# A change to a kernel

A Trainium2 kernel in Tile. Each change is traced through the code before it is run; then its result is given, and at the end why.

## The inputs

From the reference program:

~~~python
D_MODEL = 1024
BATCH = 1
SEQ = 1024
DEPTH = 1
M_HEADS = 4
M_V_DIM = 128
M_QK_DIM = 64
M_CHUNK = 64
A_HEADS = 8
A_HEAD_DIM = 64
WINDOWS = (128, 512, 2048)
DILATIONS = (1, 4, 16)
ROT_DIM = A_HEAD_DIM // 4
ROPE_THETA = 500000.0
MIX_WIDTH = M_HEADS * M_V_DIM + A_HEADS * A_HEAD_DIM
IN_SPLITS = (M_HEADS * M_QK_DIM, M_HEADS * M_QK_DIM, M_HEADS * M_V_DIM, M_HEADS * M_V_DIM,
             4 * M_HEADS, A_HEADS * A_HEAD_DIM, A_HEADS * A_HEAD_DIM, A_HEADS * A_HEAD_DIM)
IN_COLS = sum(IN_SPLITS)
D_FF = 2816
N_MOD = 9
HALF_STEP = 0.5
EPS = 1e-6
NEG_INF = -1e30
DEPTH_2 = 2
HEAD_DIM = 64
ATTN_W = D_MODEL // 2
N_Q_HEADS = ATTN_W // HEAD_DIM
N_KV_HEADS = N_Q_HEADS // 4
GQA_GROUP = N_Q_HEADS // N_KV_HEADS
KV_W = N_KV_HEADS * HEAD_DIM
CONV_W = D_MODEL // 4
CONV_HEADS = CONV_W // HEAD_DIM
CONV_K = 3
FFT_W = D_MODEL // 4
FFT_GROUP_DIM = 64
FFT_GROUPS = FFT_W // FFT_GROUP_DIM
MIX_W = ATTN_W + CONV_W + FFT_W
IN_W = sum(IN_SIZES)
GRID_W = 64
def setup_inputs(seed=0):
    out = dict(first_inputs(seed))
    for name, value in second_inputs(seed + 1).items():
        if name != "x":
            out[name + "_2"] = value
    return out
def setup_inputs(seed=0):
    import zlib
    import numpy as np
    out = dict(_drawn_inputs(seed))
    spreads = {}
    factors = {'g_ffn1': 8.0,
     'g_mix': 7.952,
     'g_q': 8.0,
     'g_k': 8.0,
     'g_mh': 51.436,
     'g_ffn2': 8.0,
     'g_final': 2.763,
     'b_ada_2': 8.0,
     'q_gain_2': 8.0,
     'k_gain_2': 8.0,
     'ln_b_2': 3.898}
    for name, (base, spread) in spreads.items():
        noise = np.random.default_rng([zlib.crc32(name.encode()), seed]).standard_normal(out[name].shape)
        drawn = base * np.exp(spread * noise) if base else spread * noise
        out[name] = __import__('jax').numpy.asarray(drawn.astype(out[name].dtype))
    for name, factor in factors.items():
        out[name] = (out[name] * factor).astype(out[name].dtype)
    return out
~~~

## The kernel

This version passes the check below. Parts that the changes do not touch are left out, as marked.

~~~python
import math
from contextlib import ExitStack
import numpy as np
import concourse.bass as bass
import concourse.tile as tile
from concourse import mybir
from concourse._compat import with_exitstack
F32 = mybir.dt.float32
F32R = mybir.dt.float32r
BF = mybir.dt.bfloat16
AF = mybir.ActivationFunctionType
OP = mybir.AluOpType
# ... lines 13 to 15 left out
P = 128
T = 1024
HT = 512
# ... lines 19 to 25 left out
NEG = -1.0e30
# ... lines 27 to 32 left out
    at = 0
# ... lines 34 to 42 left out
        self.live, self.side = [], []
    def step(self):
        self.live = [g for g in self.live if next(g, self) is not self]
# ... lines 46 to 50 left out
    def go(self, g, parts=1):
# ... lines 52 to 104 left out
class Stream:
    def __init__(self, it, rate):
        self.it, self.rate, self.due, self.held = iter(it), rate, 0.0, None
    def feed(self, pipe):
        self.due = min(self.due + self.rate, 1 + self.rate)
        while self.due >= 1:
            g = self.held or next(self.it, None)
            self.held = None
            if g is None:
# ... lines 114 to 121 left out
    def items(self):
        if self.held:
            yield self.held
        yield from self.it
class Weights:
    def __init__(self, b, views, dve=False):
        self.b, self.views, self.dve = b, views, dve
        self.load = b.fetch_w
# ... lines 130 to 133 left out
    def split(self, n):
        while len(self.w) < min(n, len(self.views)):
            self.fetch(len(self.w) + 1)
            i = len(self.w)
            self.w.append(self.b.split_w(self.stg[i], self.dve))
            self.stg[i] = None
    def begin(self, n=1):
        self.fetch(n + 2)
        self.split(n)
    def get(self, i, ahead=1):
        self.split(i + 1)
        if ahead:
            self.fetch(i + 3 + ahead)
            self.split(i + 1 + ahead)
        return self.w[i]
class Build:
    NU = 43
# ... lines 151 to 157 stand in the diff
        self.PS = ctx.enter_context(tc.tile_pool(name="pp", bufs=1, space=PSUM))
        self.D = ctx.enter_context(tc.tile_pool(name="dr", bufs=1, space=DRAM))
        self.epoch = None
        self.epoch_ins = []
        self.preload = None
        self.pipe = Pipe()
        self.ready = set()
    def U(self, dt=F32, shape=(P, T), name="u"):
        return self.S.tile(list(shape), dt, name=name, tag="u", bufs=self.NU)
    def pair(self, name="pair"):
        return self.U(F32R, (P, 2, HT), name)
    def half(self, dt=F32, name="hf"):
        return self.S.tile([P, HT], dt, name=name, tag="hf", bufs=self.NH)
    def small(self, shape, dt=F32, name="small", bufs=1):
        return self.S.tile(list(shape), dt, name=name, tag=name, bufs=bufs)
    def ps(self, shape=(P, HT), dt=F32):
        return self.PS.tile(list(shape), dt, name="ps", tag="ps", bufs=8)
    def dram(self, shape, name):
        return self.D.tile(list(shape), F32, name=name, tag=name, bufs=1)
    def use_set(self, name):
# ... lines 178 to 182 left out
        if self.preload is not None and not self.epoch_ins:
# ... lines 184 to 188 left out
    def act(self, out, in_, func, **kw):
        self.use_set(SILU if func == AF.Silu else EXPLOG)
        i = self.nc.scalar.activation(out, in_, func, **kw)
        self._after(i.ins, self.preload)
        self.epoch_ins.append(i.ins)
    def copy(self, out, in_, scale=1.0):
        self.nc.scalar.activation(out, in_, AF.Copy, scale=scale)
    def recip(self, out, in_):
        self.act(out, in_, AF.Ln)
        self.act(out, out, AF.Exp, scale=-1.0)
    def sigmoid(self, out, in_):
        self.act(out, in_, AF.Exp, scale=-1.0)
        self.act(out, out, AF.Ln, bias=1.0)
        self.act(out, out, AF.Exp, scale=-1.0)
    def rsqrt(self, out, in_, scale, eps_col):
        self.act(out, in_, AF.Ln, bias=self.eps[:, eps_col:eps_col + 1], scale=scale)
        self.act(out, out, AF.Exp, scale=-0.5)
    def split(self, src, hi, lo, dve=False):
        if dve:
            self.nc.vector.tensor_copy(hi, src)
        else:
            self.copy(hi, src)
        self.nc.vector.tensor_tensor(lo, src, hi.bitcast(F32), OP.subtract)
# ... lines 212 to 214 left out
    def load(self, dst, src):
        self.nc.sync.dma_start(dst.bitcast(F32) if dst.dtype == F32R else dst, src)
# ... lines 217 to 224 left out
        at = 0
# ... lines 226 to 232 left out
    def split_w(self, s, dve=False):
        hi = self.U(F32R, s.shape, "wh")
        lo = self.U(F32R, s.shape, "wl")
        self.split(s, hi, lo, dve)
# ... lines 237 to 240 left out
    def gemm(self, ps, w, col, H, h, parts=1, ks=None):
        n = len(H)
        mm = self.nc.tensor.matmul
        for k in ks or range(n):
# ... lines 245 to 249 left out
            if k < n - 1 and (k + 1) * parts % n == 0:
                yield
    def new_h(self, n=NK):
        return [[None, None] for _ in range(n)]
    def whole(self, H, h):
        return lambda: (id(H), h) in self.ready
    def consts(self):
        nc, a = self.nc, self.a
        self.idr = self.small([P, P], F32R, name="ident")
        self.ident = self.idr.bitcast(F32)
        f = self.half(name="identf")
        nc.sync.dma_start(f[:, :P], a["c_ident"])
        nc.vector.tensor_copy(self.idr, f[:, :P])
        self.vec = self.small([P, NVEC], name="vec")
        nc.sync.dma_start(self.vec, a["vec"])
# ... lines 265 to 274 stand in the diff
        self.zeror = self.small([P, P], F32R, name="zeror")
        nc.vector.memset(self.zeror.bitcast(F32), 0.0)
        self.alt = self.small([P, 2], F32R, name="alt")
        alt = self.small([P, 2], name="altf")
        nc.sync.dma_start(alt, a["c_alt"])
        nc.vector.tensor_copy(self.alt, alt)
        self.mod = self.small([P, 72], name="mod")
        self.mod2 = self.small([P, 48], name="mod2")
        self.coef = self.small([P, 64], name="coef")
    def v(self, name, i=None):
        at, n = VEC[name]
        return self.vec[:, at:at + n] if i is None else self.vec[:, at + i:at + i + 1]
    def load_x(self, h):
        nc = self.nc
        x = self.a["x"].rearrange("o (t p) f -> p (o t) f", p=P)
        if h == 0:
            self.X = [self.U(name="x") for _ in range(NK)]
        xin, r = [self.U(name="xin") for _ in range(4)], self.small([P, 4], name="rx", bufs=2)
# ... lines 293 to 295 left out
        sq, diag, rstd = self.U(name="sq"), self.half(name="diag"), self.half(name="rstd")
# ... lines 297 to 303 left out
        self.rsqrt(r, r, 1.0 / T, 0)
# ... lines 305 to 308 left out
        self.copy(rstd, self.total(diag))
        yield rstd
    def ada_start(self, w, c, bias, out, c0):
        mm = self.nc.tensor.matmul
        ts = []
        for q in range(4):
            ts.append(self.U(F32, (P, 2, 512), "adaw"))
            self.load(ts[q], w[c0 // HT][:, 2 * q:2 * q + 2])
        yield
        ps, f, row = self.ps(), c0 // P, self.half(name="adarow")
# ... lines 319 to 322 left out
        ps = self.ps()
        for j in range(4):
            mm(ps[:, 2 * j:2 * j + 2], row[0:1, j * P:(j + 1) * P], self.ones[0:1, 0:2], start=True, stop=True)
        self.nc.vector.tensor_tensor(out[:, f:f + 4], ps[:, 0:8:2], bias[:, f:f + 4], OP.add)
    def norm_start(self, X, r, a, s, H):
        ts = [self.half(name="xhat") for _ in range(NK)]
# ... lines 329 to 331 left out
        for i in range(2):
            for k in range(4 * i, 4 * i + 4):
                H[k][0] = p = self.pair("H")
                ak, sk = a[:, k:k + 1], s[:, k:k + 1]
                self.nc.scalar.activation(p[:, 0], ts[k], AF.Identity, bias=sk, scale=ak)
                t = self.half(name="t")
# ... lines 338 to 340 left out
    def ada(self, w, c, bias, out, c0, row=None, ahead=False, late=0):
        nc = self.nc
        def load(q):
            t = self.U(F32, (P, 2, 512), "adaw")
            self.load(t, w[c0 // HT][:, 2 * q:2 * q + 2])
            return t
# ... lines 347 to 349 left out
        acc = self.half(name="adacc")
# ... lines 351 to 360 left out
        if row is not None:
            b = self.half(name="brow")
            self.load(b[0:1], row[1])
            for _ in range(late):
                yield
            ps = self.total(acc)
# ... lines 367 to 370 left out
        for _ in range(late):
            yield
        ps = self.ps([P, 4, P])
        for j in range(4):
            nc.tensor.transpose(ps[:, j], acc[:, j * P:(j + 1) * P], self.ident)
        for _ in range(late):
            yield
        f = c0 // P
        nc.vector.tensor_reduce(out[:, f:f + 4], ps, AX.X, OP.add)
        nc.vector.tensor_tensor(out[:, f:f + 4], out[:, f:f + 4], bias[:, f:f + 4], OP.add)
    def add_sq(self, acc, x, first):
        if first:
            self.nc.scalar.activation(acc, x, AF.Square)
        else:
# ... lines 385 to 390 stand in the diff
        return ps
    def modulate(self, t, s, H, k, h):
        H[k][h] = p = self.pair("H")
        self.nc.scalar.activation(p[:, 0], t, AF.Identity, bias=s)
        self.nc.vector.scalar_tensor_tensor(p[:, 1], t, s, p[:, 0].bitcast(F32), OP.add, OP.subtract)
# ... lines 396 to 405 stand in the diff
            self.modulate(t, s[:, k:k + 1], H, k, h)
            if k in (1, 4):
                yield
        self.ready.add((id(H), h))
    def combine(self, H, B):
# ... lines 411 to 414 left out
        for k in range(4):
            x = {}
            for n, i, h in (("11", k, 0), ("12", k, 1), ("22", 4 + k, 1), ("21", 4 + k, 0)):
                x[n] = self.half(name="hs")
# ... lines 419 to 422 left out
            t = {n: self.half(name="ht") for n in ("t1", "t2", "t3", "t4")}
# ... lines 424 to 427 left out
            for n in ("t2", "t1", "t3", "t4"):
                B[n][k] = p = self.pair("T")
                self.split(t[n], p[:, 0], p[:, 1])
# ... lines 431 to 439 left out
    def products(self, pairs, view, B, post, beside, ready):
# ... lines 441 to 450 left out
        def sums(n):
            for d, (name, a, b, op) in self.SUMS.items():
                if (n - d) % 7 == 0 and 0 <= (n - d) // 7 < len(pairs):
                    i = (n - d) // 7
                    Wr[i, name] = t = self.half(name="ws")
                    nc.gpsimd.tensor_tensor(t, Wr[i, a], Wr[i, b], op)
        def prep(n):
            sums(n)
            if 0 <= n < len(seq):
                i, j = seq[n]
                W[n] = p = self.pair("W")
                self.split(Wr[i, self.SEVEN[j][0]], p[:, 0], p[:, 1])
# ... lines 463 to 470 left out
        for n, (i, j) in enumerate(seq):
# ... lines 472 to 486 left out
            if j in (0, 2, 3):
                c = self.half(name="pc")
# ... lines 489 to 493 left out
            else:
                c = self.half(name="pq")
# ... lines 496 to 499 left out
    def ffn(self, H, X, XD, wgu, wdown, gate, fill, done, late, squares=True, begin=False):
# ... lines 501 to 514 left out
        wd.load = lambda i, grp: self.fetch_rows(wdown[i], grp)
# ... lines 516 to 543 left out
        def post(f):
            g0 = yield
            self.act(g0, g0, AF.Silu)
            u1 = yield
            g1 = yield
            self.act(g1, g1, AF.Silu)
# ... lines 550 to 552 left out
            nc.vector.tensor_tensor(g0, g0, u0, OP.mult)
            nc.vector.tensor_tensor(g1, g1, u1, OP.mult)
            yield
            spill(f, 0, g0)
            yield
            spill(f, 1, g1)
# ... lines 559 to 563 left out
        def out(g, m, h, acc=None):
            A = [[act[f, 0], act[f, 1]] for f in groups[g]]
            ps = self.ps()
            yield from self.gemm(ps, wd.get(4 * g + m // 2), (m % 2) * P, A, h)
# ... lines 568 to 570 left out
            if acc is not None:
# ... lines 572 to 592 left out
        for f in range(n - 1):
            pipe.go(gu(f, 1, 0, 4), 8)
            if f == 0:
                pipe.start(sums)
                ws.split(2 * n)
# ... lines 598 to 602 left out
        def beside(i):
# ... lines 604 to 607 left out
            if i == 7 * len(rest) - 1:
                wd.split(1)
# ... lines 610 to 629 left out
        for h in range(2):
            acc = self.half(name="acc") if squares else None
            for m in range(NK):
                pipe.go(out(G - 1, m, h, acc))
                if h and m == 0:
                    late()
            pipe.step()
            pipe.aside(done(h, acc))
# ... lines 638 to 656 stand in the diff
        nc.vector.tensor_tensor(q, q, sh, OP.add)
        yield
        p = self.pair("qk")
        self.split(q, p[:, 0], p[:, 1])
        self.spill_heads(D, m, h, p)
    def keep_post(self, ps, m, h, D):
        t = self.half(name="keep")
# ... lines 664 to 666 left out
    def mixer_proj(self, H):
        nc, a, pipe = self.nc, self.a, self.pipe
        D = self.dr = {}
        for n in ("aq", "ak"):
            D[n] = self.dram([8, P, T], n)
        for n in ("mq", "mk"):
            D[n] = self.dram([4, P, T], n)
        for n in ("mv", "mo", "av"):
            D[n] = self.dram([512, T], n)
        tiles = [("gate", 0, 12)]
        for n, s, c in (("mq", 0, 2), ("mk", 2, 2), ("mv", 4, 4), ("mo", 8, 4)):
            tiles += [(n, m, s + m) for m in range(c)]
        for m in range(4):
            tiles += [(n, m, s + m) for n, s in (("aq", 13), ("ak", 17), ("av", 21))]
        ws = Weights(self, [(a["w_in"][s], NK, P) for _, _, s in tiles])
# ... lines 682 to 684 left out
        cos, sin = self.U(name="cos"), self.U(name="sin")
        gq = self.small([P, 1], name="gq1")
        shuf = [i ^ 8 for i in range(32)]
# ... lines 688 to 694 left out
        def item(i, h, ahead=1, parts=1):
            n, m, _ = tiles[i]
            ps = self.ps()
            yield from self.gemm(ps, ws.get(i, ahead), 0, H, h, parts)
            yield
            if n == "gate":
                nc.scalar.activation(z[:, HALVES[h]], ps, AF.Identity, bias=self.v("gate_bias"))
            elif n in ("mq", "mk"):
                yield from heads_post(ps, n, m, h)
            elif n in ("mv", "av"):
                yield from self.keep_post(ps, m, h, D[n])
            elif n == "mo":
                s = self.half(name="mo")
# ... lines 708 to 712 left out
            else:
                yield from self.qk_post(ps, m, h, gq if n == "aq" else self.v("g_k"), cos, sin, shuf, D[n])
# ... lines 715 to 729 left out
        def second():
            self.load(cos, a["c_cos1"])
            self.load(sin, a["c_sin1"])
            nc.vector.tensor_scalar(gq, self.v("g_q"), 0.125, None, OP.mult)
# ... lines 734 to 738 left out
    def gates(self, z):
# ... lines 740 to 743 left out
        self.act(L, L, AF.Exp, scale=-1.0)
        self.act(L, L, AF.Ln, bias=1.0)
# ... lines 746 to 761 left out
        self.ucol = self.small([P, 8, 8], name="ucol")
# ... lines 763 to 770 left out
        self.act(F, F, AF.Exp, scale=-1.0)
        D = self.dr
        for n, t in (("nM", M), ("gm", F)):
            D[n] = self.dram([8, T], n)
            for d in range(2):
                self.store(D[n][4 * d:4 * d + 4], t[64 * d:64 * d + 4])
    def mlstm_prep(self, heads):
        nc, D = self.nc, self.dr
        ld = self.load
        self.idd = self.small([P, P], F32R, name="idd")
# ... lines 781 to 784 left out
        def load(hd):
            Q1, Q2, K = (self.U(F32R, name=n) for n in ("mQ1", "mQ2", "mK"))
            nc.gpsimd.memset(Q2[64:128].bitcast(F32), 0.0)
            ld(K, D["mk"][hd])
            ld(Q1[0:64], D["mq"][hd, 0:64])
            ld(Q1[64:128], D["mq"][hd, 0:64])
            ld(Q2[0:64], D["mq"][hd, 64:128])
            vt = self.U(name="mvt")
            self.load(vt, D["mv"][hd * P:(hd + 1) * P])
            VH, VL = self.U(F32R, (P, 8, P), name="mVH"), self.U(F32R, (P, 8, P), name="mVL")
            heads[hd] = Q1, Q2, K, vt, VH, VL
            yield
        def values(hd, b):
            vt, VH, VL = heads[hd][3:]
            ps = self.ps([P, 4, P])
            for j in range(4):
                s = (4 * b + j) * P
                nc.tensor.transpose(ps[:, j], vt[:, s:s + P], self.ident)
            yield
            self.split(ps, VH[:, 4 * b:4 * b + 4], VL[:, 4 * b:4 * b + 4])
            if b:
                self.ready.add(("mlstm", hd))
        for hd in range(4):
            yield load(hd)
            for b in range(2):
                yield values(hd, b)
# ... lines 811 to 818 stand in the diff
            for d, c in ((0, HT - 1), (1, HT)):
                r = slice(4 * d, 4 * d + 4)
                self.load(cutn[:, r], D["nM"][r, c:c + 1].rearrange("r c -> c r").to_broadcast([P, 4]))
            for _ in range(4):
                yield
            nc.vector.tensor_scalar(cut, cutn, -1.0, None, OP.mult)
# ... lines 825 to 828 left out
            self.act(kw, kw, AF.Exp)
        def maxima(hd, h, d, st):
            st["nM"], st["gm"] = self.half(name="nM"), self.half(name="gm")
            r = 4 * d + hd
            for t, n in ((st["nM"], "nM"), (st["gm"], "gm")):
                self.load(t, D[n][r:r + 1, HALVES[h]].to_broadcast([P, HT]))
        def add(st, t, cs):
            if "sum" not in st:
                st["sum"] = t
            else:
                nc.gpsimd.tensor_tensor(st["sum"][:, cs], st["sum"][:, cs], t[:, cs], OP.add)
        def state(hd, h, d, st):
            Q1, Q2, K, _, VH, VL = heads[hd]
# ... lines 842 to 846 left out
            ks, kp = self.half(name="mks"), self.pair("mkp")
            for j in range(4):
                nc.scalar.activation(ks[:, j * P:(j + 1) * P], pk[:, j], AF.Copy, scale=kw[:, j, r:r + 1])
            self.split(ks, kp[:, 0], kp[:, 1])
# ... lines 851 to 860 left out
            mm(ps[:, 1], ks[:, 0:P], self.ones, start=True, stop=True)
            yield
            C = self.half(F32R, name="mC")
# ... lines 864 to 867 left out
            w = self.half(name="mw")
            self.act(w, st["nM"], AF.Exp, bias=cut[:, r:r + 1])
# ... lines 870 to 872 left out
            for i in range(2):
                for q in (Q1, Q2):
                    mm(p2[i], C[:, i * P:(i + 1) * P], q[:, HALVES[h]], start=q is Q1, stop=q is Q2)
            yield
            den, st["num"] = self.half(name="mden"), w
# ... lines 878 to 880 left out
        def block(hd, h, d, j, order, st):
            Q1, Q2, K, _, VH, VL = heads[hd]
            nM = st["nM"]
            E = self.half(name="mE")
            jh = j - 4 * h
            c0, c1 = (jh * P, HT) if d == 0 else (0, (jh + 1) * P)
            ps = self.ps()
            sl, tl, cs = slice(j * P, (j + 1) * P), slice(h * HT + c0, h * HT + c1), slice(c0, c1)
            mm(ps[:, cs], K[:, sl], Q1[:, tl], start=True, stop=False)
# ... lines 890 to 901 stand in the diff
            p = self.pair("mS")
            self.copy(p[:, 0, cs], E[:, cs])
            yield
            self.lows(p[:, 1, cs], E[:, cs], p[:, 0, cs])
            add(st, E, cs)
# ... lines 907 to 909 left out
                st["acc"] = self.ps()
            n_ = st["acc"][:, cs]
            mm(n_, VH[:, j], p[:, 0, cs], start=first, stop=False)
            mm(n_, VL[:, j], p[:, 0, cs], start=False, stop=False)
            mm(n_, VH[:, j], p[:, 1, cs], start=False, stop=last)
# ... lines 915 to 920 left out
            d_ = self.total(st["sum"])
            yield
            ad, g = self.half(name="mad"), st["gm"]
# ... lines 924 to 931 left out
                nc.vector.tensor_tensor(x, st["acc"], x, OP.add)
# ... lines 933 to 939 left out
            s = self.half(name="msig")
# ... lines 941 to 943 left out
            ps = self.total(sq)
            yield
            r = sq
            self.rsqrt(r, ps, 1.0 / P, 0)
# ... lines 948 to 952 left out
            self.split(x, p[:, 0], p[:, 1])
# ... lines 954 to 993 left out
    WIN = [min(max(P * i - 64, 0), T - 256) for i in range(8)]
# ... lines 995 to 999 left out
    def cls(r, c):
        return slice(r + 512 * c, min(T, r + 512 * (c + 1)), 4)
    def attn1_prep(self, heads):
        nc, D = self.nc, self.dr
        mm = nc.tensor.matmul
        ld = self.load
        win, strip, cls = self.WIN, self.strip, self.cls
        def load(hd):
            Q1, K1 = self.U(F32R, name="aQ1"), self.U(F32R, name="aK1")
# ... lines 1009 to 1023 stand in the diff
            vl = self.U(F32R, (P, 2, 8, 64), name="aVl")
            heads[hd] = Q1, Q2, K1, K2, self.VN[hd % 2], self.VC[hd % 2], vl, vt
            for _ in range(5):
                yield
            nc.vector.tensor_tensor(Q2[64:128].rearrange("p (i r) -> p i r", r=4),
                                    Q2[64:128].bitcast(F32).rearrange("p (i r) -> p i r", r=4),
                                    mt[64:128].bitcast(F32).rearrange("p (r i) -> p i r", r=4), OP.max)
            self.ready.add(("attn1", hd))
        def values(hd, b):
            vn, vc, vl, vt = heads[hd][4:]
            ps = self.ps([P, 8, 64])
            for j in range(8):
                s = cls(*divmod(j, 2)) if b else slice(j * P, (j + 1) * P)
                nc.tensor.transpose(ps[:, j], vt[0:64, s], self.ident[0:64, 0:64])
            yield
            self.split(ps, (vn, vc)[b][:, :, 0:64], vl[:, b])
# ... lines 1040 to 1046 stand in the diff
                if q < 4:
                    mm(ps[:, e], Q1[:, i * P:(i + 1) * P], K1[:, win[i]:win[i] + 256], start=True, stop=True)
                else:
                    r, c = divmod(i, 2)
                    mm(ps[:, e], Q1[:, cls(r, c)], K1[:, r::4], start=True, stop=True)
            yield
            for e in range(2):
# ... lines 1054 to 1056 left out
                nc.vector.tensor_tensor_reduce(ps[:, e], ps[:, e], msk.bitcast(F32), 1.0, -BIG, OP.add, OP.max,
                                               accum_out=mc[:, col:col + 1])
        def rows(hd):
            yield
            ps = self.ps([P, P])
            nc.tensor.transpose(ps[0:16], scores[hd][2], self.ident)
            yield
            r = self.small([16, P], F32R, name="mrow", bufs=2)
# ... lines 1065 to 1067 left out
        def there(hd):
            return lambda: all((n, hd // 2) in self.ready for n in ("aq", "ak", "av"))
        scores, maxd = {}, {}
        yield there(0)
# ... lines 1072 to 1074 left out
        for hd in range(9):
            if hd < 7:
                if hd > 1:
                    yield lambda: ("attn1 on", hd - 2) in self.ready
                yield there(hd + 1)
                yield load(hd + 1)
            for q in range(8):
                if hd < 8:
                    yield maxima(hd, q)
# ... lines 1084 to 1090 stand in the diff
                        yield lambda: hd - 1 in maxd
                        yield load2(hd - 1)
                    elif q > 5:
                        yield values(hd - 1, q - 6)
            if hd < 8:
                yield rows(hd)
    def attn1(self, YD, Y, heads, beside):
# ... lines 1098 to 1102 left out
        def classes(hd, c, st):
            Q1, Q2, K1, K2, vn, vc, vl = heads[hd][:7]
            E, Eh = exps()
            for b in range(2):
                ps = self.ps([P, 2, 256])
                for e in range(2):
                    r = 2 * b + e
                    mm(ps[:, e], K1[:, cls(r, c)], Q1[:, r::4], start=True, stop=False)
                    mm(ps[:, e], K2[:, cls(r, c)], Q2[:, r::4], start=False, stop=False)
                    mm(ps[:, e], self.idr, self.cadd[:, P - P * c:384 - P * c], start=False, stop=True)
                self.act(E[:, 2 * b:2 * b + 2], ps, AF.Exp)
            yield
            self.copy(Eh, E)
            yield
            El = self.U(F32R, (P, 4, 256), name="aEl")
            self.lows(El, E, Eh, pool=True)
            yield
            if c == 0:
                st["acc"] = [self.ps([P, 2, 256]) for _ in range(2)]
# ... lines 1122 to 1134 left out
        def band(hd, q, st):
            Q1, Q2, K1, K2, vn, vc, vl = heads[hd][:7]
            E, Eh = exps()
            for b in range(2):
                ps = self.ps([P, 2, 256])
                for e in range(2):
                    i = 4 * q + 2 * b + e
                    ks, qs = slice(i * P, (i + 1) * P), slice(win[i], win[i] + 256)
                    mm(ps[:, e], K1[:, ks], Q1[:, qs], start=True, stop=False)
                    mm(ps[:, e], K2[:, ks], Q2[:, qs], start=False, stop=False)
                    mm(ps[:, e], self.idr, self.badd[:, strip(i)], start=False, stop=True)
                self.act(E[:, 2 * b:2 * b + 2], ps, AF.Exp)
            yield
            self.copy(Eh, E)
            yield
            El = self.U(F32R, (P, 4, 256), name="aEl")
            self.lows(El, E, Eh, pool=True)
            yield
            if q == 0:
                st["acc2"] = acc = [self.ps() for _ in range(2)]
# ... lines 1155 to 1196 left out
        for hd in range(8):
# ... lines 1198 to 1241 left out
        def load(h):
            for k in range(3):
                Y[k][h] = self.pair("y")
                self.load(Y[k][h], YD[4 + k, h].rearrange("s p n -> p s n"))
            yield
# ... lines 1247 to 1289 left out
    def moments(self, x):
        nc = self.nc
        b, mv = self.small([P, 2, 6], name="bn", bufs=2), self.small([P, 3], name="mv", bufs=4)
# ... lines 1293 to 1296 left out
    def standard(self, x, out):
        mv = self.moments(x)
        yield
        self.rsqrt(mv[:, 2:3], mv[:, 1:2], 1.0, 1)
        yield
        self.nc.vector.tensor_scalar(out, x, mv[:, 0:1], mv[:, 2:3], OP.subtract, OP.mult)
    def to_features(self, us, a, s, H, h):
        nc = self.nc
        def item(k):
# ... lines 1306 to 1309 left out
            t = self.half(name="ht")
            H[k][h] = p = self.pair("H")
            ps = ps.rearrange("p a b -> p (a b)")
            nc.scalar.activation(t, ps, AF.Identity, bias=s[:, k:k + 1], scale=a[:, k:k + 1])
# ... lines 1314 to 1320 left out
    def from_ffn(self, X, g, XT, a, s, H, h):
        nc = self.nc
        us = {}
        def item(t):
            ps = [self.ps([P, 4, P]) for _ in range(2)]
# ... lines 1326 to 1328 left out
            x, r = self.U(name="xt"), self.small([P, 3], name="rms", bufs=2)
# ... lines 1330 to 1334 left out
            self.rsqrt(r[:, 2:3], r[:, 2:3], 1.0 / T, 0)
# ... lines 1336 to 1340 left out
            yield from self.standard(x, u)
# ... lines 1342 to 1345 left out
        yield from self.to_features(us, a, s, H, h)
    def layer(self, l, H, XT, late, nxt=None):
        nc, a, pipe = self.nc, self.a, self.pipe
        mm = nc.tensor.matmul
        D = self.dr = {}
        D["q"], D["k"] = self.dram([8, P, T], f"q_{l}"), self.dram([2, P, T], f"k_{l}")
        D["v"], D["ga"] = self.dram([P, T], f"v_{l}"), self.dram([512, T], f"ga_{l}")
        YD = D["y"] = self.dram([4, 2, 2, P, HT], f"y2_{l}")
        tiles = {}
# ... lines 1355 to 1366 left out
        cos, sin = self.U(name="cos"), self.U(name="sin")
        self.load(cos, a["c_cos2"])
        self.load(sin, a["c_sin2"])
        gq = self.small([P, 1], name="gq2", bufs=2)
        nc.vector.tensor_scalar(gq, self.v("q_gain_2", l), 0.125, None, OP.mult)
        shuf = [i ^ 16 for i in range(32)]
        fu = [self.U(name="fu") for _ in range(2)]
        G = [self.U(name="fgate") for _ in range(2)]
        conv = {}
        def silu(ps, out):
            s = self.half(name="sil")
            self.sigmoid(s, ps)
            nc.vector.tensor_tensor(out, s, ps, OP.mult)
        def item(i, h, ahead=1, parts=1):
            n, m = (early + rest)[i]
            hs = HALVES[h]
            ps = self.ps()
# ... lines 1384 to 1392 stand in the diff
                self.copy(fu[m][:, hs], ps)
            elif n == "gf":
                silu(ps, G[m][:, hs])
            elif n == "ga":
                s = self.half(name="ga")
# ... lines 1398 to 1404 left out
            elif n == "cc":
                p, o = conv[m]
                nc.vector.tensor_tensor(p[:, hs], ps, o[:, hs], OP.mult)
                if h:
# ... lines 1409 to 1411 left out
                    nc.vector.scalar_tensor_tensor(o[:, 1:], p[:, :T - 1], w[0], o[:, 1:], OP.mult, OP.add)
                    nc.vector.scalar_tensor_tensor(o[:, :T - 1], p[:, 1:], w[2], o[:, :T - 1], OP.mult, OP.add)
# ... lines 1414 to 1418 left out
            else:
                o = conv[m][1][:, hs]
                s = self.half(name="gc")
# ... lines 1422 to 1425 left out
                self.split(o, p[:, 0], p[:, 1])
# ... lines 1427 to 1441 left out
        prep.rate = self.R4
# ... lines 1443 to 1448 left out
        def ahead(j):
# ... lines 1450 to 1452 left out
            wso.split(j - 1)
        us = [{}, {}]
        def tokens(t, early=False):
# ... lines 1456 to 1467 left out
            def residual(c):
                hs = HALVES[c]
                nc.vector.tensor_tensor(z[:, hs], ps[c], g1[:, hs], OP.mult)
# ... lines 1471 to 1517 left out
        g1 = self.row(self.g1[l], "g1")
# ... lines 1519 to 1619 left out
    def attn2_prep(self, l, heads):
        nc, D = self.nc, self.dr
# ... lines 1622 to 1624 left out
        def load_kv(kv):
            K1, K2 = self.U(F32R, name="bK1"), self.U(F32R, name="bK2")
# ... lines 1627 to 1631 left out
            vt = self.U(name="bvt")
# ... lines 1633 to 1643 left out
        def load(hd):
            Q1 = self.U(F32R, name="bQ1")
            ld(Q1, D["q"][hd])
            scores[hd] = Q1, KV[hd // 4], self.small([P, 24], name="bmc", bufs=3)
            yield
# ... lines 1649 to 1656 left out
        def rows(hd):
            mc = scores[hd][2]
# ... lines 1659 to 1668 left out
        def load2(hd):
            Q1, kv, _ = scores[hd]
# ... lines 1671 to 1685 left out
        scores, maxd = {}, {}
        yield from begin(0)
        for hd in range(9):
# ... lines 1689 to 1698 left out
    def attn2(self, l, Y, heads, late, beside):
        nc, D = self.nc, self.dr
        mm = nc.tensor.matmul
        def block(hd, j, st):
            Q1, Q2, K1, K2, vh, vl = heads[hd]
            ks = slice(j * P, (j + 1) * P)
            E, Eh = self.U(name="bE"), self.U(F32R, name="bEh")
# ... lines 1706 to 1717 left out
                st["acc"] = [self.ps(), self.ps()]
# ... lines 1719 to 1746 left out
        for hd in range(8):
# ... lines 1748 to 1760 left out
    def run(self):
        nc, a, pipe = self.nc, self.a, self.pipe
        self.consts()
        cs = self.small([P, 8], name="cs")
# ... lines 1765 to 1779 left out
        self.g1 = [self.dram([1, T], f"g1{l}") for l in range(2)]
# ... lines 1781 to 1821 left out
        for _ in range(2):
# ... lines 1823 to 1834 left out
        for _ in ffn:
# ... lines 1836 to 1845 left out
        prep, rest = self.mlstm_prep(heads), Stream(second(), self.R1)
        for _ in range(3):
# ... lines 1848 to 1850 left out
        prep1 = Stream(self.attn1_prep(heads1), self.R5)
# ... lines 1852 to 1858 left out
        XT = [self.dram([T, T], f"xres{l}") for l in range(2)]
        c1 = [self.small([P, 8], name=f"c1{l}") for l in range(2)]
        H4, H5 = self.new_h(), self.new_h()
        def to_layer(h, acc):
            if h == 0:
                self.gf = self.row(a["g_final"], "gfin")
            yield from self.from_ffn(X, self.gf, XT[0], c1[0], mod2[:, 0:8], H4, h)
        layer1 = self.layer(1, H5, XT[1], lambda: None)
        layer0 = self.layer(0, H4, XT[0], lambda: next(layer1), (XT[1], c1[1], mod2[:, 24:32], H5))
# ... lines 1868 to 1871 left out
        head = Stream(head, self.R3)
        pipe.weave(self.mlstm(YD, heads), Stream(prep, 0.18), rest, prep1, attn, head, drain=False)
        prep1.rate = self.R2
        rest.rate = self.R6
        pipe.weave(attn.items(), rest, prep1, head)
        for _ in out:
# ... lines 1878 to 1883 left out
        for l in range(2):
            nc.vector.tensor_scalar(c1[l], mod2[:, 24 * l + 8:24 * l + 16], 1.0, None, OP.add)
        for _ in ffn:
# ... lines 1887 to 1890 left out
        for _ in layer0:
# ... lines 1892 to 1895 left out
        for _ in layer1:
# ... lines 1897 to 1905 left out
def tables():
    f = np.float32
    out = {}
    pos = np.arange(T, dtype=f)
    d = np.arange(P) % 64
    inv = (500000.0 ** (-2.0 * np.arange(8) / 16)).astype(f)
    ang = (pos[None, :] * inv[d % 8][:, None]).astype(np.float64)
    rot = (d < 16)[:, None]
    out["c_cos1"] = np.where(rot, np.cos(ang), 1.0).astype(f)
    out["c_sin1"] = np.where(rot, np.where((d < 8)[:, None], -np.sin(ang), np.sin(ang)), 0.0).astype(f)
    inv = (f(1.0) / (10000.0 ** (np.arange(0, 32, 2) / 32)).astype(f)).astype(f)
    row, col = np.floor(np.arange(T) / 64).astype(f), (np.arange(T) % 64).astype(f)
    p2 = np.where((d < 32)[:, None], row[None, :], col[None, :]).astype(f)
    ang = (p2 * inv[d % 16][:, None]).astype(f).astype(np.float64)
    out["c_cos2"] = np.cos(ang).astype(f)
    out["c_sin2"] = np.where((d % 32 < 16)[:, None], -np.sin(ang), np.sin(ang)).astype(f)
    n = np.arange(64)
    w = 2 * np.pi * ((n[:, None] * n[None, :]) % 64) / 64
    z = np.zeros((64, 64))
    bd = lambda m: np.block([[m, z], [z, m]])
    out["c_dft64"] = np.concatenate([bd(np.cos(w)), bd(np.sin(w))], axis=1).astype(f)
    n = np.arange(512)
    dft = np.zeros((2, 2, 512, 256))
    for e in range(2):
        w = 2 * np.pi * ((n[:, None] * (2 * n[None, :256] + e)) % T) / T
# ... lines 1931 to 1938 stand in the diff
    n = near.astype(int) + (x % 4 == 0)
    out["c_cadd"] = np.array([NEG, LOG1, LOG2])[n].astype(f)
    return out
def layouts(i):
    out = {}
    f = np.float32
    def cols(v):
        v = np.asarray(v).reshape(-1)
        return np.ascontiguousarray(v.reshape(-1, P).T)
# ... lines 1948 to 1950 left out
    two = lambda v: np.tile(np.asarray(v).reshape(-1, 64), (1, 2)).T
    parts = dict(c=cols(i["c"]), b_ada=cols(i["b_ada"]), g_ffn1=cols(i["g_ffn1"]), g_mix=cols(i["g_mix"]),
                 g_ffn2=cols(i["g_ffn2"]), g_final=cols(i["g_final"]), g_mh=cols(i["g_mh"]),
                 g_q=two(i["g_q"]), g_k=two(i["g_k"]), gate_bias=gb, c_2=cols(i["c_2"]),
                 b_ada_2=cols(i["b_ada_2"]), q_gain_2=two(i["q_gain_2"]), k_gain_2=two(i["k_gain_2"]),
                 conv_w_2=cols(i["conv_w_2"]), ln_g_2=cols(i["ln_g_2"]), ln_b_2=cols(i["ln_b_2"]))
    out["vec"] = np.ascontiguousarray(np.concatenate([parts[n] for n in VEC], axis=1))
    out["c_ident"] = np.eye(P, dtype=f)
    wi = np.asarray(i["w_in"])[0]
    wg = np.zeros((T, P), f)
    for g in range(4):
        wg[:, 32 * g:32 * g + 4] = wi[:, 1536 + 4 * g:1540 + 4 * g]
    out["w_in"] = slabs(np.concatenate([wi[:, :1536], wg, wi[:, 1552:]], axis=1), P)
    for n, c in (("w_ada", HT), ("w_gu1", P), ("w_gu2", P), ("w_down1", 256), ("w_down2", 256), ("w_out", 256)):
        out[n] = slabs(np.asarray(i[n])[0], c)
    for n, c in (("w_ada_2", HT), ("w_in_2", P), ("w_out_2", HT)):
        out[n] = np.stack([slabs(w, c) for w in np.asarray(i[n])])
# ... lines 1968 to 1978 left out
def kernel(**inputs):
    import concourse.bacc as bacc
    from concourse.bass_utils import run_bass_kernel_spmd
# ... lines 1982 to 1986 left out
    a["out"] = nc.dram_tensor("out_0", (1, T, T), F32, kind="ExternalOutput").ap()
# ... lines 1988 to 1991 left out
~~~

## The check

Each version is built for the chip and then run in the instruction-level simulator with its race detector on. The run must end, and the outputs must be finite and agree with the reference within bounds. A version can fail by a data race, a semaphore race, a deadlock, NaN or inf, wrong values, a read of memory that it has not written, or a refusal by the build. The simulator fills memory that was never written with NaN and refuses most reads of bytes that still belong to an earlier tile. Tile gives a tile its slot at its first write; tiles of one tag take their slots in the order in which the code first writes them, while other ready work may be reordered; a deadlock over slots is found when the kernel is built.

## Change 1, to the kernel above

~~~diff
--- before.py
+++ after.py
@@ -151,7 +151,7 @@
     NH = 14
     NA = 4
     NE = 6
-    R1, R2, R3, R4, R5, R6 = 0.5, 2.6, 0.5, 1.3, 0.4, 1.0
+    R1, R2, R3, R4, R5, R6 = 0.42, 2.6, 0.5, 1.3, 0.6, 1.0
     def __init__(self, ctx, tc, a, taps=None, stop=None):
         self.tc, self.nc, self.a, self.taps, self.stop = tc, tc.nc, a, taps or {}, stop
         self.S = ctx.enter_context(tc.tile_pool(name="sb", bufs=1))
@@ -265,10 +265,11 @@
         self.onesr = self.small([P, P], F32R, name="ones")
         self.ones = self.onesr.bitcast(F32)
         nc.vector.memset(self.ones, 1.0)
-        self.bd = self.small([P, P], name="bd")
-        nc.vector.memset(self.bd, 0.0)
-        nc.vector.memset(self.bd[0:64, 0:64], 1.0)
-        nc.vector.memset(self.bd[64:128, 64:128], 1.0)
+        self.bd = self.small([P, P], F32R, name="bd")
+        bd = self.bd.bitcast(F32)
+        nc.vector.memset(bd, 0.0)
+        nc.vector.memset(bd[0:64, 0:64], 1.0)
+        nc.vector.memset(bd[64:128, 64:128], 1.0)
         self.eps = self.small([P, 2], name="eps")
         nc.vector.memset(self.eps[:, 0:1], EPS)
         nc.vector.memset(self.eps[:, 1:2], LN_EPS)
@@ -385,6 +386,15 @@
             sq = self.half(name="sq")
             self.nc.scalar.activation(sq, x, AF.Square)
             self.nc.vector.tensor_tensor(acc, acc, sq, OP.add)
+    def parts(self, x):
+        p = [self.half(F32R, name="sp") for _ in range(2)]
+        self.split(x, *p)
+        return p
+    def total2(self, p, ones):
+        ps = self.ps()
+        for i in range(2):
+            self.nc.tensor.matmul(ps, ones, p[i], start=i == 0, stop=i == 1)
+        return ps
     def total(self, acc):
         ps = self.ps()
         self.nc.tensor.matmul(ps, self.ones, acc, start=True, stop=True)
@@ -396,10 +406,12 @@
     def norm_mod(self, X, a, s, H, h, acc, r=None):
         nc = self.nc
         yield
+        if r is None:
+            p = self.parts(acc)
         yield
         if r is None:
             r = self.half(name="rstd")
-            self.rsqrt(r, self.total(acc), 1.0 / T, 0)
+            self.rsqrt(r, self.total2(p, self.onesr), 1.0 / T, 0)
         for k in range(NK):
             t = self.half(name="nrm")
             nc.vector.scalar_tensor_tensor(t, X[k][:, HALVES[h]], a[:, k:k + 1], r, OP.mult, OP.mult)
@@ -638,19 +650,24 @@
     def spill_heads(self, D, m, h, p):
         for e in range(2):
             self.store(D[2 * m + e].rearrange("(s p) n -> p s n", s=2)[:, :, HALVES[h]], p[64 * e:64 * e + 64])
-    def qk_post(self, ps, m, h, gain, cos, sin, shuf, D):
+    def qk_post(self, ps, m, h, gain, cos, sin, shuf, D, parts=False):
         nc = self.nc
-        q, r, sh = self.half(name="q"), self.half(name="r"), self.half(name="sh")
+        q, r = self.half(name="q"), self.half(name="r")
         self.copy(q, ps)
         nc.scalar.activation(r, ps, AF.Square)
-        yield
-        yield
-        pm = self.ps()
-        nc.tensor.matmul(pm, self.bd, r, start=True, stop=True)
+        p = self.parts(r) if parts else None
+        yield
+        yield
+        if parts:
+            pm = self.total2(p, self.bd)
+        else:
+            pm = self.ps()
+            nc.tensor.matmul(pm, self.bd.bitcast(F32), r, start=True, stop=True)
         yield
         self.rsqrt(r, pm, 1.0 / 64, 0)
         nc.vector.scalar_tensor_tensor(q, q, gain, r, OP.mult, OP.mult)
         yield
+        sh = self.half(name="sh")
         nc.vector.stream_shuffle(sh, q, shuf)
         nc.vector.tensor_tensor(q, q, cos[:, HALVES[h]], OP.mult)
         nc.vector.tensor_tensor(sh, sh, sin[:, HALVES[h]], OP.mult)
@@ -811,8 +828,6 @@
     def mlstm(self, YD, heads):
         nc, D = self.nc, self.dr
         mm = nc.tensor.matmul
-        tri = self.small([P, 2, P], name="tri")
-        self.load(tri, self.a["c_tri"])
         cut, cutn = (self.small([P, 8], name=n) for n in ("mcut", "mcutn"))
         kw = self.small([P, 4, 8], name="mkw")
         def weights():
@@ -890,12 +905,9 @@
             mm(ps[:, cs], K[:, sl], Q2[:, tl], start=False, stop=True)
             u = self.ucol[:, j, 4 * d + hd:4 * d + hd + 1]
             g0, g1 = jh * P, (jh + 1) * P
-            r0, r1 = (g1, c1) if d == 0 else (c0, g0)
-            g = E[:, g0:g1]
-            nc.vector.scalar_tensor_tensor(g, nM[:, g0:g1], u, tri[:, d], OP.add, OP.add)
-            self.act(g, g, AF.Exp)
-            if r1 > r0:
-                self.act(E[:, r0:r1], nM[:, r0:r1], AF.Exp, bias=u)
+            self.act(E[:, cs], nM[:, cs], AF.Exp, bias=u)
+            g, sign = E[:, g0:g1], 1 - 2 * d
+            nc.gpsimd.affine_select(g, g, [[sign, P]], OP.is_ge, 0.0, base=0, channel_multiplier=-sign)
             yield
             first, last = j == order[0], j == order[-1]
             nc.vector.tensor_tensor(E[:, cs], E[:, cs], ps[:, cs], OP.mult)
@@ -1009,15 +1021,16 @@
             ld(Q1, D["aq"][hd])
             ld(K1[0:64], D["ak"][hd, 0:64])
             ld(K1[64:128], D["ak"][hd, 0:64])
-            scores[hd] = Q1, K1, self.small([P, 16], name="amc", bufs=4)
+            vt = self.U(name="avt")
+            self.load(vt[0:64], D["av"][64 * hd:64 * hd + 64])
+            scores[hd] = Q1, K1, self.small([P, 16], name="amc", bufs=4), vt
             yield
         def load2(hd):
-            Q1, K1, _ = scores[hd]
+            Q1, K1, _, vt = scores[hd]
             Q2, K2 = self.U(F32R, name="aQ2"), self.K2[hd % 2]
             ld(Q2[0:64], D["aq"][hd, 0:64])
             ld(K2[0:64], D["ak"][hd, 64:128])
-            vt, mt = self.U(name="avt"), self.U(F32R, name="amt")
-            self.load(vt[0:64], D["av"][64 * hd:64 * hd + 64])
+            mt = self.U(F32R, name="amt")
             for t, i in ((Q2, 0), (mt, 8)):
                 v = maxd[hd][i:i + 8].rearrange("(o a) b -> o (a b)", o=1)
                 self.load(t[64:128], v.to_broadcast([64, T]))
@@ -1040,7 +1053,7 @@
             if b:
                 self.ready.add(("attn1 v", hd))
         def maxima(hd, q):
-            Q1, K1, mc = scores[hd]
+            Q1, K1, mc, _ = scores[hd]
             ps = self.ps([P, 2, 256])
             for e in range(2):
                 i = 2 * (q % 4) + e
@@ -1084,7 +1097,7 @@
                 if hd > 0:
                     if q == 1:
                         if hd == 1:
-                            yield lambda: all(there(i)() for i in range(8))
+                            yield lambda: all(there(i)() for i in range(6))
                             self.attn1_consts()
                         if hd > 2:
                             yield lambda: ("attn1 done", hd - 3) in self.ready
@@ -1384,9 +1397,9 @@
             yield from self.gemm(ps, ws.get(i, ahead), 0, H, h, parts)
             yield
             if n == "q":
-                yield from self.qk_post(ps, m, h, gq, cos, sin, shuf, D["q"])
+                yield from self.qk_post(ps, m, h, gq, cos, sin, shuf, D["q"], True)
             elif n == "k":
-                yield from self.qk_post(ps, m, h, self.v("k_gain_2", l), cos, sin, shuf, D["k"])
+                yield from self.qk_post(ps, m, h, self.v("k_gain_2", l), cos, sin, shuf, D["k"], True)
             elif n == "v":
                 yield from self.keep_post(ps, 0, h, D["v"])
             elif n == "fu":
@@ -1931,8 +1944,6 @@
         dft[e, 0], dft[e, 1] = np.cos(w), -np.sin(w)
     out["c_dft"] = np.stack([[slabs(m, 256)[0] for m in e] for e in dft.astype(f)])
     out["c_alt"] = np.tile(np.where(np.arange(P) % 2, -1.0, 1.0).astype(f)[:, None], (1, 2))
-    x = np.arange(P)[None, :] - np.arange(P)[:, None]
-    out["c_tri"] = np.stack([np.where(x < 0, NEG, 0.0), np.where(x > 0, NEG, 0.0)], axis=1).astype(f)
     x = np.arange(384)[None, :] - P - np.arange(P)[:, None]
     near = np.abs(x) <= 64
     out["c_badd"] = np.where(near, LOG1, NEG).astype(f)
~~~

### Trace

1. The hunks in order.
 - `R1` goes from 0.5 to 0.42 and `R5` from 0.4 to 0.6. These are weave rates only.
 - `bd` becomes F32R and its memsets go through a bitcast.
 - New `parts` takes two F32R tiles of tag `hf`. New `total2` takes one `ps` bank and issues two matmuls.
 - `norm_mod` calls `parts(acc)` one yield before the old `total`.
 - `qk_post` gains a `parts` flag, and the `sh` allocation moves down.
 - `tri` and its load go away. The diagonal mask becomes `affine_select` on GpSimd after the Exp.
 - `avt` moves from `load2` to `load`, and `scores` grows to four entries.
 - `range(8)` becomes `range(6)` before `attn1_consts`.
 - Layer q and k pass `True`. `c_tri` leaves `tables`.

2. `bd`: who writes it before it is read? `consts` zeroes all of it and then puts 1.0 in the two 64x64 diagonal blocks, through `bd = self.bd.bitcast(F32)`. The later reads are `self.bd` in `total2` and `self.bd.bitcast(F32)` in the old branch. Both dtypes are 4 bytes wide and 0 and 1 are exact. In the false branch both matmul operands are F32, and in the true branch both are F32R. Nothing mixes.

3. `total2`: is the accumulation well formed? At i = 0, `start=True, stop=False`; at i = 1, `start=False, stop=True`. The output is [128, 512] F32, 2048 bytes, one whole bank. No other group shares that tile, so the Trainium skill's warning on two open groups in one bank and quadrant is not met. `parts` writes hi by ScalarE copy into F32R and lo by VectorE subtraction, so hi + lo carries the fp32 sum closely. With `onesr` it gives the column sum that `self.ones` gave.

4. `norm_mod`: `p` is bound under `r is None` and read under the same condition, so no unbound name arises. Does the earlier read of `acc` catch it before its last addition? In `ffn`, the h loop runs `pipe.go(out(G - 1, m, h, acc))` for m = 0..7, then `pipe.step()`, then `pipe.aside(done(h, acc))`. The m = 7 item has its gemm in `go`, and the explicit step advances it once before `done` is queued. The new read comes after one further yield instead of two. The yields between `gemm` and `add_sq` in `out` (lines 568 to 592) and the order of live and side work in the pipe are left out. The explicit step, plus the remaining yield, leaves room for the addition, but this stays open rather than closed by a printed line.

5. `qk_post`: can the 14 `hf` slots run into a cycle? `sh` formerly was named at the top but first written by `stream_shuffle`, so moving its allocation does not move its slot. With the flag, each item writes q, r, sp, sp. Taking one new item per step, when the first item reaches `sh` the held set is q1, q2, r2, q3, r3, sp3 twice, q4, r4, sp4 twice. That is 11, and 12 with `sh`. After item 5 joins, the set is q1, sh1, q2, q3, r3, q4, r4, sp4 twice, q5, r5, sp5 twice, which is 13. The sp tiles leave after their matmuls and r leaves after the `scalar_tensor_tensor`; neither release writes a new `hf` tile. Other half tiles in flight can delay this count, but no printed cycle appears.

6. The mask's geometry. For d = 0, `sign` = 1, so the kept condition is x - p >= 0. The removed table put NEG where x - p < 0, so the same elements survive. For d = 1, `sign` = -1 gives p - x >= 0, and the table put NEG where x - p > 0. That matches too. The range: for h = 0, j = 0, d = 0, `cs` = 0:512 and g is 0:128. For j = 3, `cs` = 384:512 and g is all of it. For h = 1, j = 4, d = 1, jh = 0 and `cs` = 0:128. One Exp over `cs` covers exactly g and the old r0:r1. GpSimd touches only SBUF here, and in-place on the same elements is plain. Tile orders ScalarE to GpSimd to the VectorE multiply.

7. The mask's values. Before, NEG was added ahead of Exp, so masked entries became 0. Now Exp runs on `nM[t] + u[s]` for masked s as well. For s after t, u can exceed the running maximum at t, since softplus terms from `gates` accumulate over up to 127 steps. Can that pass the fp32 limit of about 88? With mean softplus 0.7 the rise is about 89, and `g_mix` carries a factor of 7.952, so overflow to inf inside E is possible. The deciding bias and scan lines are left out. Does inf reach an output? `affine_select` with fill 0.0 chooses rather than multiplies, so such an entry is replaced before `tensor_tensor(E, E, ps, mult)`; an additive or multiplicative mask would have given NaN. Unmasked entries keep u - M <= 0. The only exposure is a check that objects to a transient inf, and this remains the largest doubt on values.

8. `c_tri` and `tri`: the shown uses were the load in `mlstm`, the `scalar_tensor_tensor` and the table. All three are removed together. `NEG` is still defined and still used by `c_badd`.

9. `avt` in `load`: are the bytes written before the load? `load(hd + 1)` follows `yield there(hd + 1)`, and `there` requires ("av", hd // 2), so rows 64*hd to 64*hd + 63 of `D["av"]` are spilled. The first yield is `there(0)` for head 0. The transposes read only `vt[0:64]`, the half that is loaded. Both unpackings now take four entries, and `rows` still uses index 2, the `amc` tile. `heads[hd]` still ends in `vt`, so `values` is intact.

10. `range(6)`: it demands pairs 0, 1 and 2 and no longer pair 3. Could a head of pair 3 be read unspilled? Loads for heads 6 and 7 pass `there(6)` and `there(7)`, so the data order holds. The effect is on tag `u`: the constants may take slots while the last three projection weights are still to come, and `avt` is held one head longer. The 43 slots and `attn1_consts` cannot be totalled from the printed lines. Progress of projections is driven by `rest`, which needs weight slots; those come from `u` in code order, and `attn1 on` bounds prefetch to two heads. No cycle shows in printed code, though this is where a build-time slot deadlock would sit.

11. Weighing. No certain fault was met. In rank, the doubts are a transient inf ahead of the select, then a slot deadlock on `u` or `hf`, then the one-yield-earlier read of `acc`. The riskiest new access is the Exp over masked entries, closed for the outputs by `nc.gpsimd.affine_select(g, g, [[sign, P]], OP.is_ge, 0.0, ...)`, which discards them before the multiply. The forecast is that the version passes, with moderate confidence.

Verdict before the run: it passes the check (chance of passing: 62 in 100).

### Result

The version deadlocked.

~~~text
DeadlockException: Deadlock detected!
Tile wl_8759 (needed by I-8761, InstTensorTensor from kernel.py::211) is waiting for a slot of tag 'u' of pool 'sb' (bufs=43); all of that tag's slots are held by H_5512, H_5517, H_5539, H_5544, H_5549, H_5571, H_5576, H_5581, H_5713, H_5718, H_5742, H_5747, H_5752, H_5769, H_5774, H_5779, aK1_7559, aK1_7650, aK1_8389, aK20_8714, aK21_8721, aQ1_7558, aQ1_7649, aQ1_8388, aQ2_8728, aVh_8717, aVh_8719, aVh_8724, aVh_8726, avt_7563, avt_7654, avt_8393, cos_5658, mK_7921, mQ1_7919, mQ2_7920, mVH_7929, mVL_7930, msk_7520, sin_5659, stg_8323, stg_8555, wh_8758.
Tile nM_8944 (needed by I-8946, InstDMACopy from kernel.py::216) is waiting for a slot of tag 'hf' of pool 'sb' (bufs=14); all of that tag's slots are held by gm_7966, gm_8162, gm_8397, gm_8586, gm_8736, mE_8751, mE_8811, mE_8887, mE_8909, mks_8871, nM_8735, q_8805, q_8881, r_8882.
If the tiles on a line above must be live at the same time, raise bufs= for their tag or give some of them another tag.
  line 1999, in kernel: with tile.TileContext(nc) as tc:
~~~

## Trying a fix

Step 10 named this place: `range(6)` lets `attn1_consts` and `load2` run before pair 3 is projected. In the `u` list, aK20, aK21, four aVh and aQ2 take seven of 43 slots beside sixteen H, so wl_8759 starves. A repair must restore the wait for all pairs.

~~~diff
--- before.py
+++ after.py
@@ -1098,5 +1098,5 @@
                     if q == 1:
                         if hd == 1:
-                            yield lambda: all(there(i)() for i in range(6))
+                            yield lambda: all(there(i)() for i in range(8))
                             self.attn1_consts()
                         if hd > 2:
~~~

At wl_8759 the seven slots come back: 44 wanted becomes 37, leaving six, the size of one further mLSTM load. The `hf` line should clear too, since mE and mks tiles wait for mS and mkp pairs of tag `u`. The three early avt tiles stay, and the changed rates move the constants against later work whose slots cannot be totalled from printed lines. A second deadlock there is the main risk, but the seven-slot relief weighs more. Chance of passing: 70 in 100.

The patched version produced NaN or inf.

~~~text
NonfiniteError: dt.float32@nM_6478_set:[[512, 128], [1, 512]]_acted has 2449 nonfinite elements, 3.73687744140625%
~~~

### A second try, on top of the first

The first fault is gone: the build ends without a deadlock, and the doubt of step 7 that it hid now shows. The message names an activated view of nM_6478, 128 partitions by 512 columns; 2449 of 65536 elements is its 3.7369 percent. `self.act(E[:, cs], nM[:, cs], AF.Exp, bias=u)` reads that whole width when j = 0 with d = 0 or jh = 3 with d = 1. Its diagonal block has 8128 masked entries, where `u` need not lie below the running maximum, so Exp can overflow. `affine_select` discards the inf only afterwards, while the check rejects it at the activation. The old `tri` add put NEG in first. A repair must mask before Exp; selecting from `nM` into E keeps one Exp and no table.

~~~diff
--- before.py
+++ after.py
@@ -905,8 +905,8 @@
             mm(ps[:, cs], K[:, sl], Q2[:, tl], start=False, stop=True)
             u = self.ucol[:, j, 4 * d + hd:4 * d + hd + 1]
-            g0, g1 = jh * P, (jh + 1) * P
-            self.act(E[:, cs], nM[:, cs], AF.Exp, bias=u)
-            g, sign = E[:, g0:g1], 1 - 2 * d
-            nc.gpsimd.affine_select(g, g, [[sign, P]], OP.is_ge, 0.0, base=0, channel_multiplier=-sign)
+            sign = 1 - 2 * d
+            nc.gpsimd.affine_select(E[:, cs], nM[:, cs], [[sign, c1 - c0]], OP.is_ge, NEG, base=d * jh * P,
+                                    channel_multiplier=-sign)
+            self.act(E[:, cs], E[:, cs], AF.Exp, bias=u)
             yield
             first, last = j == order[0], j == order[-1]
~~~

Masked entries enter Exp as NEG + u and leave as 0; kept ones have u + nM at most 0. For d = 0 the condition is x - p >= 0 from column c0; for d = 1 it is jh * P + p - x >= 0, so every column outside the diagonal block is kept. Tile counts stay the same. E is now first written by GpSimd, which may shift the order of ready work, a small risk beside later faults not yet reached. Chance of passing: 84 in 100.

The patched version passed the check.

The run confirms both patches together: the version passes, though it was not run on a chip. The deadlock is cured; the second patch forms no masked overflow, curing that fault for the check. Given up are the `range(6)` overlap and the 128-column select. "when j = 0 with d = 0" is too narrow: jh = 0, so j = 4 too. "at most 0" rests on the left-out lines of `gates`. Both sentences on what a repair "must" do are too strong: no other repair was run, and the deadlock message itself names more buffers or another tag.

## Why change 1 failed

The check's text decides the first fault: tiles of one tag are first written in code order, so a weight traced after `attn1_consts` cannot pass its tiles. The sixteen `H` pairs are inputs of the remaining projections and leave only when those have run; the starved weight belongs to them, which closes the circle. The wait on all pairs had kept the constants behind that phase.

The second fault has its own rule: the run stops at a nonfinite result of an activation, even where the next instruction would replace it. Adding `tri` before Exp had kept such values from forming. By the code, the select's fill of 0.0 would have replaced the inf before the multiply, so this objection is the checker's.

On a chip. The build stops while the instructions are being ordered, so no program exists and nothing reaches a chip.

The trace in hindsight. Step 10 found the place but saw no circle there: "No cycle shows in printed code". It assumed that weights still obtain slots because "those come from `u` in code order"; that same order places them behind the constants.

The count was largely printable. At `hd == 1`, `q == 1`, `load` has likely run for heads 0, 1 and 2: nine tiles. `self.K2[hd % 2]`, `self.VN[hd % 2]` and `self.VC[hd % 2]` suggest six more. With `H`, `cos` and `sin` that makes 33 before `msk`, `aQ2`, mLSTM and weights. Step 10's "`attn1 on` bounds prefetch to two heads" is false: that wait begins only at `hd > 1`. Its "`avt` is held one head longer" is false too: for heads from 1 on, `load(hd + 1)` comes two rounds of the loop before that head's `load2(hd - 1)`.

Step 5 counted `hf` for items with `parts`, but `mixer_proj` calls `qk_post` without it, and mLSTM's need for `u` pairs was not linked.

Step 7 named the exposure that the second run met, "a check that objects to a transient inf". Step 11 ranked it first, yet took the access as closed because the outputs were safe, and forecast a pass. Step 7 is wrong that an additive mask after Exp would itself give NaN: inf plus the finite `NEG` stays inf. The new `R1` and `R5` stand in the patched version, so they needed no undoing.

To carry over. When a change lets long-lived tiles be allocated before a producer phase ends, count the shared tag at that moment, and check that the producer's remaining tiles are not queued behind those that wait for it. When a mask moves behind Exp, ask what Exp gives on the masked entries, not only what reaches the output.
